# A change to a kernel

A Trainium2 kernel in raw Bass. Each change is traced through the code before it is run; then its result is given, and at the end why.

## The inputs

From the reference program:

~~~python
D_MODEL = 1024
BATCH = 1
SEQ = 512
DEPTH = 2
GRID_W = 64
CTX_LEN = 256
HEAD_DIM = 64
N_HEADS_A = 8
N_KV_A = 2
N_HEADS_B = 8
N_HEADS_C = 8
N_KV_C = 2
MIX_WIDTH = HEAD_DIM * (N_HEADS_A + N_HEADS_B + N_HEADS_C)
Q_BLOCK = 128
NB_ROWS = 8
NB_COLS = 16
WINDOW = 128
ROPE_THETA = 10000.0
EPS = 1e-6
IN_SIZES = (
    N_HEADS_A * HEAD_DIM, N_KV_A * HEAD_DIM, N_KV_A * HEAD_DIM,
    N_HEADS_B * HEAD_DIM, N_HEADS_B * HEAD_DIM, N_HEADS_B * HEAD_DIM,
    N_HEADS_C * HEAD_DIM, N_KV_C * HEAD_DIM, N_KV_C * HEAD_DIM,
    MIX_WIDTH,
)
IN_WIDTH = sum(IN_SIZES)
N_EVEN = (DEPTH + 1) // 2
N_ODD = DEPTH // 2
RNN_WIDTH = D_MODEL // 2
LRU_HEADS = 8
LRU_HEAD_DIM = RNN_WIDTH // LRU_HEADS
LRU_CONV = 4
LRU_C = 8.0
LRU_A_MIN = 0.9
LRU_A_MAX = 0.999
HYENA_WIDTH = D_MODEL // 2
HYENA_ORDER = 2
HYENA_SHORT_CONV = 3
FILTER_EMB = 33
FILTER_HIDDEN = 64
HYENA_DECAY_TARGET = 1e-2
HYENA_FAST_PCT = 0.3
HYENA_SLOW_PCT = 1.5
HYENA_SHIFT = 0.05
CONF_KERNEL = 31
N_MOD = 6
def setup_inputs(seed=0):
    out = dict(first_inputs(seed))
    for name, value in second_inputs(seed + 1).items():
        if name != "x":
            out[name + "_2"] = value
    return out
def setup_inputs(seed=0):
    import zlib
    import numpy as np
    out = dict(_drawn_inputs(seed))
    spreads = {}
    factors = {'q_norm_a': 8.0,
     'k_norm_a': 8.0,
     'rpb_b': 8.0,
     'sink_c': 8.0,
     'conv_a_b_2': 3.457,
     'lru_br_2': 64.0,
     'lru_bi_2': 38.52,
     'conv_b_b_2': 7.634,
     'cf_b1_2': 8.0,
     'cf_dw_b_2': 8.0,
     'cf_ln_g_2': 2.8,
     'cf_ln_b_2': 33.04,
     'cf_b2_2': 24.26,
     'norm2_g_2': 2.72}
    for name, (base, spread) in spreads.items():
        noise = np.random.default_rng([zlib.crc32(name.encode()), seed]).standard_normal(out[name].shape)
        drawn = base * np.exp(spread * noise) if base else spread * noise
        out[name] = __import__('jax').numpy.asarray(drawn.astype(out[name].dtype))
    for name, factor in factors.items():
        out[name] = (out[name] * factor).astype(out[name].dtype)
    return out
~~~

## The kernel

This version passes the check below. Parts that the changes do not touch are left out, as marked.

~~~python
import numpy as np
import concourse.bass as bass
from concourse import mybir
from contextlib import ExitStack
P = 128
D = 1024
KT = D // P
N = 512
NC = 256
NA = N + NC
TT = N // P
DEPTH = 2
HD = 64
GRID_W = 64
ROWS = N // GRID_W
N_EXPERTS = 16
CAP = 2 * N // N_EXPERTS
EPS = 1e-6
RING = 4
RING_MORE = 2
UNIT = 2048
MASKED = -1e30
PAIRS = [("B", j) for j in range(4)] + [("A", j) for j in range(4)] + [("C", j) for j in range(4)]
LRU_BEFORE = [0, 3, 5, 8]
HYENA_UNITS = ["window", "dft_in", "dft_out"]
TAPS = ROWS - 1
# ... lines 27 to 51 left out
NEAR_FROM = {0: 0, 1: 64, 2: 192, 3: 320, 6: 384}
BIAS_N = 6 * P
MOD_UNITS = 4
FIRST_STEPS = 2
# ... lines 56 to 59 left out
MODS_DONE = [sum(MOD_ROWS[x][0] <= g for x, _ in MOD_OPS) for g in range(4)]
ROW_DONE = [sum(x <= row for x, _ in MOD_OPS) for row in range(len(MOD_ROWS))]
STEPS = [6 * len(PAIRS), TT * len(PAIRS)]
SECOND_VECTORS = 3
def mod_step(x):
# ... lines 65 to 71 stand in the diff
        return [("mm", i, what, part, k) for part in range(parts) for k in range(KT)]
    def by_tokens(tiles):
        return [("vt", i, t, k) for t in tiles for k in range(KT)]
    if kind == "B":
        out = through("k", 2) + through("q", parts) + through("v", 2)
# ... lines 77 to 88 left out
    if kind == "C":
        return out + gates[:KT] + [("rope_q", i)] + gates[KT:] if parts == 2 else out + gates + [("rope_q", i)]
    if parts == 2:
        return out + gates[:KT] + [("norm_q", i)] + gates[KT:] + [("rope_q", i)]
    return out + [("norm_q", i)] + gates + [("rope_q", i)]
def weight(item):
# ... lines 95 to 111 stand in the diff
            at = min(int(done * tiles / total), tiles - 1)
            done += weight(item)
            if item[0].startswith(("norm_", "rope_")):
                least = min(at + (before is not None and before >= at), tiles - 1)
            at = max(at, least)
            before = at
# ... lines 118 to 124 stand in the diff
        if n >= 0:
            order.append(("T", n))
            at = n + (STEPS[0] if layer else 0)
# ... lines 128 to 134 stand in the diff
            order.append(("E", n + 1))
        if layer == 0 and n == MODS_SECOND:
            order.append(("vectors", 1))
        order += todo
        if n >= 0:
            if not slots[n]:
                order.append(("clock", 2))
            order.append(("O", n))
    return steps, order
MODS_SECOND = 7 * 6 - 1
def unit_order():
    first = [("ada", 0, u) for u in range(MOD_UNITS * FIRST_STEPS)]
# ... lines 147 to 153 stand in the diff
    first += [("w_in_2", 0, u) for u in range(10)]
    first += [(table, 0, 0) for table in HYENA_UNITS]
    first += [("w_out_2", 0, u) for u in range(4)]
    second = [("cf_w1", 0, u) for u in range(8)] + [("cf_w2", 0, u) for u in range(4)]
    return first, second
PRODUCTS = [(1, "X"), (2, "Z"), (6, "X"), (5, "Y"), (7, "X"), (3, "Y"), (4, "X")]
OUT_TILES = 6
SQUARES_BEFORE = {"attention": [KT, 2 * KT], "even": 4 * KT}
class Count:
# ... lines 163 to 165 left out
        self.seen = {}
# ... lines 167 to 169 left out
    def next(self, name, k=1):
        self.seen[name] = self.seen.get(name, 0) + k
        return self.value(self.seen[name], self.per.get(name, 0))
# ... lines 173 to 181 left out
    def next_unit(self, k=1):
        self.units += k
        return self.units - 1
    def next_pj(self):
        self.pj_bank = 1 - self.pj_bank
        self.pj += 1
        return self.use_pj(self.pj_bank)
# ... lines 189 to 210 left out
def build(nc, A):
# ... lines 212 to 215 left out
    first_units, second_units = unit_order()
    MOE_UNITS = 24
    MOE_PAIRS = N_EXPERTS // 2
    MOE_ALL = MOE_UNITS * MOE_PAIRS
    MOE_RING = 16
# ... lines 221 to 224 left out
    with ExitStack() as ctx:
        def sb(name, shape):
            return ctx.enter_context(nc.sbuf_tensor(name, shape, F))
        def pb(name, shape):
            return ctx.enter_context(nc.psum_tensor(name, shape, F))
        W = sb("W", [P, RING + RING_MORE, UNIT])
        MODV = W[:, RING, :].rearrange("p (c k) -> p c k", c=2)
        MODW = W[:, RING + 1, :].rearrange("p (s k) -> p s k", s=2)
        XC = sb("XC", [P, KT, NA])
        HT = sb("HT", [P, KT, NA])
# ... lines 235 to 243 left out
        ARENA_N = 24000
        ARENA_AND_RS = sb("ARENA", [P, ARENA_N + NA])
        ARENA = ARENA_AND_RS[:, 0:ARENA_N]
        RS = ARENA_AND_RS[:, ARENA_N:]
        BIG = [pb(f"BIG{s}", [P, 1024]) for s in range(2)]
        PT = pb("PT", [P, 1024])
        PJ = [pb(f"PJ{s}", [P, 512]) for s in range(2)]
        MODP = PJ[1]
        def const(name, a=0, n=None):
            n = n if n is not None else dict(CONSTS)[name]
            return CONST[:, COFF[name] + a:COFF[name] + a + n]
# ... lines 255 to 275 left out
        at = Arena()
        U = at(12, NA)
        Q_AT = at.at
        Q = at(2, NA)
        K = at(2, NA)
        V = at(2, 7, P)
        SQT = at(NA)
        GATE_T = at(NA)
        SG = at(2, NA)
# ... lines 285 to 287 left out
        ROPE_AT = at.at
# ... lines 289 to 291 left out
        at = Arena()
# ... lines 293 to 301 left out
        LT = at(NA)
# ... lines 303 to 309 left out
        at.at = lru_start
# ... lines 311 to 320 left out
        at.at = hyena_tail
# ... lines 322 to 330 left out
        FILT_W = FILT_W3[0:65, :].rearrange("p (o w n) -> p o w n", o=2, w=2)
# ... lines 332 to 337 left out
        at = Arena()
        CU = at(KT, N)
        CY = at(KT, N)
# ... lines 341 to 343 left out
        at = Arena()
        HTOK = at(TT, D)
        XS = at(KT, P)
        HX = at(D)
# ... lines 348 to 353 left out
        PROBS = at(TT, N_EXPERTS)
        SLOT = at(TT, N_EXPERTS + 2)
        MAX8 = at(8)
        SMALL = at(16)
# ... lines 358 to 361 left out
        at.at = conformer_end
# ... lines 363 to 380 left out
        def sem(name):
            return ctx.enter_context(nc.semaphore(name))
        consts_loaded = sem("consts_loaded")
        x_loaded = sem("x_loaded")
        ctx2_loaded = sem("ctx2_loaded")
        unit_loaded = [sem(f"unit_loaded{s}") for s in range(RING)]
# ... lines 387 to 397 left out
        rs_ready = sem("rs_ready")
        h_scaled = sem("h_scaled")
        h_ready = sem("h_ready")
        qk_squared = sem("qk_squared")
        qk_rs = sem("qk_rs")
# ... lines 403 to 408 stand in the diff
        max_ready = sem("max_ready")
        probs_exp = sem("probs_exp")
        probs_scaled = sem("probs_scaled")
        t_filled = sem("t_filled")
# ... lines 413 to 418 left out
        o_read = sem("o_read")
# ... lines 420 to 463 left out
        probs_ready = sem("probs_ready")
        slots_ready = sem("slots_ready")
        logits_exp = sem("logits_exp")
        onehot_ready = sem("onehot_ready")
# ... lines 468 to 473 stand in the diff
            return TOKEN_SUMS[:, x, 0:OUT_TILES * n].rearrange("p (k n) -> p k n", n=n)
        def weight_sum(pair, x):
            if pair == 0:
                return FIRST_WEIGHT_SUMS[:, x, :]
# ... lines 478 to 506 left out
        def by_columns(tokens):
            return tokens.rearrange("p (r c) -> p c r", c=GRID_W)
# ... lines 509 to 514 left out
        def token_tile(t):
            first = t // 2 + 2 * P * (t % 2)
            return slice(first, first + 2 * P - 1, 2)
        block = ctx.enter_context(nc.Block())
# ... lines 519 to 521 left out
        def _(sp):
# ... lines 523 to 579 left out
            for u in range(len(second_units)):
                n = ring_base[0] + u
                before = moe_base[0] + MOE_ALL - (MOE_RING - u if u < RING else RING - u)
# ... lines 583 to 590 left out
        def _(pool):
# ... lines 592 to 597 left out
            def load_mod_rows(x):
                if x >= 2:
                    pool.wait_ge(mod_made, ROW_DONE[x - 2])
                pool.dma_start(MODW[:, x % 2, :], A["mod_rows"][x]).then_inc(mod_loaded[x % 2], 16)
            def load_mod_vectors(which):
                if which == 1:
                    pool.wait_ge(mod_made, MODS_DONE[1])
                pool.dma_start(MODV, A["mod_vectors"][which]).then_inc(mod_vectors_loaded, 16)
            def free_at(x):
                return max(mod_step(y) for y, (row, _) in enumerate(MOD_OPS) if row == x)
# ... lines 608 to 613 stand in the diff
            for layer in range(DEPTH):
                pool.dma_start(ROUTER[:, layer * KT * N_EXPERTS:(layer + 1) * KT * N_EXPERTS], A["router"][layer]).then_inc(router_loaded, 16)
# ... lines 616 to 623 stand in the diff
                else:
                    load_mod_vectors(1)
            pool.wait_ge(h_scaled, 4 * KT)
            pool.dma_start(XC[:, :, N:NA], A["ctx2"]).then_inc(ctx2_loaded, 16)
            pool.wait_ge(mod_made, len(MOD_OPS))
            pool.dma_start(W[:, RING, :], A["lru"]).then_inc(lru_w_loaded, 16)
            pool.dma_start(W[:, RING + 1, :], A["filt_w3"]).then_inc(filt_w_loaded, 16)
            pool.wait_ge(h_ready, KT * 6)
            pool.dma_start(FSMALL, A["filt_small"]).then_inc(hyena_loaded, 16)
        @block.tensor
        def _(pe):
            me = Count()
            unit = {"n": 0, "open": 0}
            def mm(out, lhsT, rhs, start, stop, skip=False):
                ins = pe.matmul(out, lhsT, rhs, start=start, stop=stop, skip_group_check=skip)
                if unit["open"]:
                    assert not (start and stop)
                    ins.then_inc(unit_used, unit["open"])
                    unit["open"] = 0
                return ins
            def next_unit():
                n = unit["n"]
                unit["n"] += 1
                pe.wait_ge(unit_loaded[n % RING], 16 * (n // RING + 1))
                return W[:, n % RING, :]
            def unit_done():
                unit["open"] += 1
# ... lines 651 to 742 left out
            def next_pj():
                use = me.next_pj()
                if use[1]:
                    pe.wait_ge(pj_free[use[0]], use[1])
                return use
            def attention(layer):
                steps, order = schedule(layer)
                nq = NA if layer == 0 else N
                k_ready, q_ready, v_ready, raw_use, buf_of, weights = {}, {}, {}, {}, {}, {}
                units_through = {}
                steps_before = me.steps
# ... lines 754 to 760 stand in the diff
                    if what == "mm":
                        _, i, which, part, k = item
                        if (part, k) == (0, 0) and which in ("k", "q"):
                            weights[which] = next_unit().rearrange("p (k n) -> p k n", k=KT)
                            if which == "k":
# ... lines 766 to 773 left out
                        if which == "k" and i == 0:
                            pe.wait_ge(h_ready, me.next("h_ready"))
                        last = mm(PJ[use[0]][:, 0:b - a], w[:, k, cols], HT[:, k, a:b], k == 0, k == KT - 1)
                        if k == KT - 1:
                            last.then_inc(pj_filled, 1)
                            raw_use[which, i] = use
                            if PAIRS[i][0] == "B":
# ... lines 781 to 786 stand in the diff
                            use = next_pj()
                        last = mm(PJ[use[0]][:, t % 4 * P:t % 4 * P + P], HT[:, k, t * P:t * P + P],
                                  weights["k"][:, k, P:2 * P], k == 0, k == KT - 1)
                        if k == KT - 1 and t in (3, 5):
                            last.then_inc(pj_filled, 1)
                        if k == KT - 1 and t == 5:
                            unit_done()
# ... lines 794 to 805 stand in the diff
                        pe.wait_ge(qk_squared, me.next("qk_squared"))
                        for a, b in ((0, N), (N, NA if what == "norm_k" else nq)):
                            if b > a:
                                use = next_pj()
                                pe.matmul(PJ[use[0]][:, 0:b - a], const("blk"), SQT[:, a:b],
                                          start=True, stop=True).then_inc(pj_filled, 1)
                    elif what.startswith("rope_"):
                        if PAIRS[x][0] == "A":
                            pe.wait_ge(qk_normed, me.next("qk_normed"))
                        else:
                            raw = raw_use[what[5:], x]
                            pe.wait_ge(pj_free[raw[0]], raw[1] + 1)
                        src = K[:, kv % 2, 0:N] if what == "rope_k" else Q[:, x % 2, 0:N]
                        use = next_pj()
                        pe.matmul(PJ[use[0]][:, 0:N], const("rot"), src, start=True, stop=True)\
                            .then_inc(pj_filled, 1)
# ... lines 822 to 827 left out
                    elif what == "S":
# ... lines 829 to 841 left out
                        if t < TT and kind == "B":
                            starts = [NEAR_FROM[tile] for tile in NEAR_TILES[t]]
                            pieces = [(starts[0], 2 * P)] if starts[1] == starts[0] + P else [(y, P) for y in starts]
                            for y, (start, width) in enumerate(pieces):
                                for h in range(2):
                                    rows = slice(HD * h, HD * h + HD)
# ... lines 848 to 850 left out
                        elif t < TT:
                            a, b = (0, TT) if kind == "A" else (max(t - 1, 0), min(t + 1, TT - 1) + 1)
                            for h in range(2):
                                rows = slice(HD * h, HD * h + HD)
                                pe.matmul(BIG[h][:, N - (b - a) * P:N], Q[rows, i % 2, t * P:t * P + P],
                                          keys[rows, a * P:b * P], start=True, stop=True)
                        for h in range(2):
                            rows = slice(HD * h, HD * h + HD)
                            pe.matmul(BIG[h][:, N:NA], Q[rows, i % 2, t * P:t * P + P], keys[rows, N:NA],
                                      start=True, stop=True).then_inc(scores_filled, 1)
                    elif what in ("T", "T2"):
                        i, t = steps[x]
                        tiles = prob_tiles(PAIRS[i][0], t)
# ... lines 864 to 880 left out
                    elif what == "O":
# ... lines 882 to 889 left out
                        tiles = key_tiles(kind, t)
# ... lines 891 to 1025 left out
                                                    HY[:, c, token_tile(2 * half + t)], const("ident"))
# ... lines 1027 to 1126 left out
            def experts(layer):
# ... lines 1128 to 1198 left out
                def expert_pair(done, last_pair):
# ... lines 1200 to 1244 left out
                    for t in range(TT):
                        ins = pe.transpose(PT[:, t * P:t * P + P],
# ... lines 1247 to 1262 left out
                    for f in range(KT):
                        ins = pe.transpose(PT[:, f * P:f * P + P], HX[:, of_tile(f)], const("ident"))
# ... lines 1265 to 1327 left out
        def _(act):
# ... lines 1329 to 1346 left out
            def root_of_mean(n, summed=False):
                if not summed:
                    k_use = me.next_big()
                    act.wait_ge(big_filled, me.fills(k_use))
                    act.activation(RS[:, 0:n], BIG[k_use % 2][:, 0:n], ACT.Copy).then_inc(big_free[k_use % 2], 1)
                k_use = me.next_big()
                act.wait_ge(big_filled, me.fills(k_use))
                act.activation(RS[:, 0:n], BIG[k_use % 2][:, 0:n], ACT.Ln, bias=EPSC[:, 0:1],
                               scale=1.0 / (D if summed else 32 * D))\
                    .then_inc(big_free[k_use % 2], 1)
                act.wait_ge(big_free[k_use % 2], me.over(k_use))
                act.activation(RS[:, 0:n], RS[:, 0:n], ACT.Exp, scale=-0.5).then_inc(rs_ready, 1)
            def shift_all(n, shift):
                for c, (a, b) in enumerate(((0, N), (N, n))):
                    for k in range(KT if b > a else 0):
                        act.wait_ge(h_scaled, me.next("h_scaled"))
                        act.activation(HT[:, k, a:b], HT[:, k, a:b], ACT.Identity, bias=shift(k, c)).then_inc(h_ready, 1)
            def attention(layer):
# ... lines 1365 to 1371 stand in the diff
                        _, i, which, part, k = item
                        if which == "k" and (part, k) == (0, 0):
                            kv += 1
                        if k == 0:
                            use = me.next_pj()
# ... lines 1377 to 1381 left out
                        act.wait_ge(pj_filled, use[2])
                        src = PJ[use[0]][:, 0:b - a]
                        if which == "g":
                            act.activation(GATE_T[:, a:b], src, ACT.Tanh, scale=0.5).then_inc(gate_tanh, 1)
                            continue
                        dst = {"k": K[:, kv % 2, :], "q": Q[:, i % 2, :], "v": SQT}[which]
                        scale = HD ** -0.5 if which == "q" and kind != "A" else 1.0
                        out = dst[:, a:b]
                        if kind == "B" and part == 0:
                            out, src = out.rearrange("p (c r) -> p c r", r=ROWS), by_columns(src)
                        act.activation(out, src, ACT.Copy, scale=scale).then_inc(pj_free[use[0]], 1)
                        if kind == "A" and b == n:
                            if which == "q" and j == 0:
# ... lines 1395 to 1400 stand in the diff
                    elif what == "v_tokens":
                        me.next_pj()
                        me.next_pj()
                    elif what.startswith("norm_"):
                        n = NA if what == "norm_k" else nq
                        scale, bias = (1.0 / HD, 0) if what == "norm_k" else (1.0, 1)
                        for a, b in ((0, N), (N, n)):
                            if b > a:
                                use = me.next_pj()
                                act.wait_ge(pj_filled, use[2])
                                act.activation(SQT[:, a:b], PJ[use[0]][:, 0:b - a], ACT.Ln,
                                               bias=EPSC[:, bias:bias + 1], scale=scale)\
                                    .then_inc(pj_free[use[0]], 1)
                        act.wait_ge(pj_free[use[0]], use[1] + 1)
# ... lines 1415 to 1421 stand in the diff
                            me.next("qk_normed")
                    elif what.startswith("rope_"):
                        me.next_pj()
                    elif what == "E":
                        i, t = steps[x]
# ... lines 1427 to 1453 left out
            def square(raw):
                k_use, dst, n = raw
                act.wait_ge(pj_free[k_use[0]], k_use[1] + 1)
                act.activation(SQT[:, 0:n], dst[:, 0:n], ACT.Square).then_inc(qk_squared, 1)
                act.preload_act_table_set("natural_log_exp_and_others")
# ... lines 1459 to 1559 left out
            def conformer():
# ... lines 1561 to 1591 left out
                uses = list(range(me.big, me.big + KT))
# ... lines 1593 to 1669 left out
        def _(dve):
# ... lines 1671 to 1690 left out
            def add_squares(n, m, before):
                if m >= 2:
                    dve.wait_ge(squares, before + m)
                    ins = dve.tensor_tensor(HT[:, m - 1, 0:n], HT[:, m - 1, 0:n], HT[:, m - 2, 0:n], ALU.add)
# ... lines 1695 to 1698 left out
            def norm(n, weight, group, scale_chunk, dst, done, summed=False):
# ... lines 1700 to 1705 left out
                for c in range(2 if n > N else 1):
                    a, b = (0, N) if c == 0 else (N, NA)
                    for k in range(KT):
                        factor = COEF[:, c * KT + k:c * KT + k + 1] if group is not None else weight[:, k:k + 1]
                        dve.scalar_tensor_tensor(dst[:, k, a:b], XC[:, k, a:b], factor, RS[:, a:b],
                                                 ALU.mult, ALU.mult).then_inc(done, 1)
            def add_gated(n, gates, before, tiles=range(KT)):
                for m in tiles:
                    k_use = me.next_big()
                    dve.wait_ge(big_filled, me.fills(k_use))
                    for c in range(2 if n > N else 1):
                        a, b = (0, N) if c == 0 else (N, NA)
                        ins = dve.scalar_tensor_tensor(XC[:, m, a:b], BIG[k_use % 2][:, a:b], gates(m, c),
# ... lines 1719 to 1728 stand in the diff
                        _, i, which, part, k = item
                        if which == "k" and (part, k) == (0, 0):
                            kv += 1
                        if k == 0:
                            use = me.next_pj()
                        if k == KT - 1 and which == "g":
                            a, b = (0, N) if part == 0 else (N, NA)
                            dve.wait_ge(gate_tanh, me.next("gate_tanh"))
                            dve.scalar_tensor_tensor(SG[:, i % 2, a:b], GATE_T[:, a:b], 1.0,
                                                     PJ[use[0]][:, 0:b - a], ALU.add, ALU.mult)\
                                .then_inc(pj_free[use[0]], 1)
                    elif what == "vt":
                        if item[2] in (0, 4) and item[3] == 0:
# ... lines 1742 to 1750 stand in the diff
                        dve.wait_ge(qk_rs, me.next("qk_rs"))
                        dst, n, w = (K[:, kv % 2, :], NA, "kn") if what == "norm_k" else (Q[:, x % 2, :], nq, "qn")
                        dve.scalar_tensor_tensor(dst[:, 0:n], dst[:, 0:n], vec(w, layer), SQT[:, 0:n],
                                                 ALU.mult, ALU.mult).then_inc(qk_normed, 1)
                        dve.wait_ge(qk_normed, me.next("qk_normed"))
                    elif what.startswith("rope_"):
                        dst = K[:, kv % 2, 0:N] if what == "rope_k" else Q[:, x % 2, 0:N]
                        use = me.next_pj()
                        dve.wait_ge(pj_filled, use[2])
# ... lines 1760 to 1762 left out
                        dve.tensor_tensor(ROPE_T, PJ[use[0]][:, 0:N], const("sin"), ALU.mult)\
                            .then_inc(pj_free[use[0]], 1)
                        link(dve.tensor_tensor(dst, dst, const("cos"), ALU.mult))
                        dve.wait_ge(pj_free[use[0]], use[1] + 1)
                        dve.tensor_tensor(dst, dst, ROPE_T, ALU.add).then_inc(qk_roped, 1)
# ... lines 1768 to 1798 left out
                dve.wait_ge(o_read, me.steps)
                outputs_from_products(layer, nq)
            def weight_sums_of(layer, pair):
                at = out_units[layer] + 2 * pair
                for n in (at, at + 1):
                    dve.wait_ge(unit_loaded[n % RING], 16 * (n // RING + 1))
# ... lines 1805 to 1808 left out
                dve.tensor_tensor(s2, s1, a[:, 0:half], ALU.subtract).then_inc(weight_sums, 1)
                dve.wait_ge(weight_sums, me.next("weight_sums"))
                dve.tensor_tensor(s3, a[:, 0:half], b[:, 0:half], ALU.subtract)
                dve.tensor_tensor(s4, a[:, half:2 * half], s2, ALU.subtract).then_inc(weight_sums, 1)
                me.next("weight_sums")
            out_units = [first_units.index(("w_out", layer, 0)) for layer in range(DEPTH)]
# ... lines 1815 to 1820 stand in the diff
                        parts = [(n, min(nq, N), 0), (N, nq, 1)] if nq > N else [(n, nq, 0)]
                    for a, b, c in parts:
                        off = n if second else 0
                        ins = dve.scalar_tensor_tensor(XC[:, m, a:b], source[:, a - off:b - off], mod(layer, 2, m, c),
                                                       XC[:, m, a:b], ALU.mult, ALU.add)
                    ins.then_inc(products_read, 1)
                def read(pair, position):
                    m = 2 * pair
                    source = product_banks(me, pair)[PRODUCTS[position][1]]
                    dve.wait_ge(products_filled, products_through(layer, pair, position + 1))
                    if position:
                        dve.wait_ge(products_read, products_through(layer, pair, position))
                    add(m + (position in (3, 4, 6)), position in (2, 3, 4, 5), source)
                    if position in (5, 6):
                        dve.wait_ge(products_read, products_through(layer, pair, position + 1))
                        add_squares(nq, m + position - 5, before)
                early, late = U[:, 0:OUT_TILES, :], U[:, OUT_TILES:, :]
                t1, t2, t3, t4 = (token_sum(x, n) for x in range(4))
# ... lines 1839 to 1852 left out
            def values(kv, part, use, tiles=6):
                dve.wait_ge(pj_filled, use[2])
                a, b = (0, 4) if part == 0 else (4, tiles)
                dve.tensor_copy(V[:, kv % 2, a:b, :].rearrange("p a b -> p (a b)"), PJ[use[0]][:, 0:(b - a) * P])\
                    .then_inc(pj_free[use[0]], 1)
            def maximum(layer, i, h, t, c):
# ... lines 1859 to 1861 left out
                if kind == "B" and t < TT:
# ... lines 1863 to 1865 left out
                    a, _ = score_span(kind, t)
                    ins = dve.tensor_tensor(out[:, a:N], out[:, a:N],
# ... lines 1868 to 1883 left out
            def convolve(dst, raw, n, taps, weight, bias):
                link(dve.tensor_scalar(dst, raw[:, 0:n], weight(0), bias, ALU.mult, ALU.add))
                for j in range(1, taps):
                    ins = dve.scalar_tensor_tensor(dst, raw[:, j:j + n], weight(j), dst, ALU.mult, ALU.add)
# ... lines 1888 to 1890 left out
            def even_layer():
# ... lines 1892 to 1943 left out
                def lru_scans(t):
                    for d in range(2):
# ... lines 1946 to 1948 left out
                        if d == 0:
                            link(dve.tensor_tensor_scan(h[:, N:NA], a[:, N:NA], LT[:, N:NA], 0.0, ALU.mult, ALU.add))
                            ins = dve.tensor_tensor_scan(h[:, 0:N], a[:, 0:N], LT[:, 0:N], h[:, NA - 1:NA],
# ... lines 1952 to 2226 left out
    half = HD // 2
# ... lines 2228 to 2267 left out
def lay_out(x):
# ... lines 2269 to 2305 left out
                   np.cumsum([0, 512, 128, 128, 512, 512, 512, 512, 128, 128])))
    def pair_cols(i):
        kind, j = PAIRS[i]
        base = {"A": 0, "B": 512, "C": 1024}[kind]
        heads = (2 * j, 2 * j + 1) if kind == "B" else (j, j + 4)
# ... lines 2311 to 2321 stand in the diff
            mixed = pair_cols(i)
            own = mixed - {"A": 0, "B": 512, "C": 1024}[kind]
            w_in_units.append(np.concatenate([off["q" + kind] + own, off["gate"] + mixed]))
    out_rows = np.concatenate([pair_cols(i) for i in range(12)])
    order2 = np.concatenate([np.arange(512, 1024), np.arange(512), np.arange(1024, 2560)])
# ... lines 2327 to 2357 left out
    first, second = unit_order()
# ... lines 2359 to 2407 left out
~~~

## The check

Each version is built for the chip and then run in the instruction-level simulator with its race detector on. The run must end, and the outputs must be finite and agree with the reference within bounds. A version can fail by a data race, a semaphore race, a deadlock, NaN or inf, wrong values, a read of memory that it has not written, or a refusal by the build. The simulator fills memory that was never written with NaN and refuses most reads of bytes that still belong to an earlier tile.

## Change 1, to the kernel above

~~~diff
--- before.py
+++ after.py
@@ -65,7 +65,51 @@
     first = sum(g < 2 for g, _ in (MOD_ROWS[y] for y, _ in MOD_OPS))
     late = SECOND_VECTORS if x >= first else 0
     return late + x * (sum(STEPS) - SECOND_VECTORS - 1) // len(MOD_OPS)
+BLOCK_PRODUCTS = [1, 2, 6, 5, 7, 3, 4]
+BLOCK_K = KT // 2
+BLOCK_N = NA // 2
+def by_blocks(i, which, first=0, end=len(BLOCK_PRODUCTS)):
+    return [("block", i, which, position, k) for position in range(first, end) for k in range(BLOCK_K)]
+def inserted_by_blocks(i):
+    kind, j = PAIRS[i]
+    out = []
+    if i == 0:
+        out += [("mm", i, what, part, k) for what in ("k", "v") for part in range(2) for k in range(KT)]
+    elif kind == "B":
+        out += by_blocks(i, "kv")
+    elif kind == "A" and j == 0:
+        out += by_blocks(i, "kv", 0, 6) + [("square", i, "k")] + by_blocks(i, "kv", 6)
+        out += [("next", i), ("v_tokens", i), ("norm_k", i)]
+    elif j == 0:
+        out += by_blocks(i, "kv") + [("next", i), ("v_tokens", i)]
+    if kind == "A":
+        out += by_blocks(i, "qg", 0, 6) + [("square", i, "q")] + by_blocks(i, "qg", 6) + [("norm_q", i)]
+    else:
+        out += by_blocks(i, "qg")
+    out.append(("tanh", i))
+    if i == 0:
+        return out + [("v_tokens", i), ("gate", i)]
+    if j == 0 and kind != "B":
+        out.append(("rope_k", i))
+    return out + [("next", i)] + ([("gate", i), ("v_tokens", i)] if kind == "B" else [("rope_q", i), ("gate", i)])
+def block_slots(i, tiles):
+    todo = inserted_by_blocks(i)
+    early = BLOCK_K if PAIRS[i - 1][0] != "B" else 0
+    room = tiles if PAIRS[i][0] == "B" else tiles - 1
+    total, done, least, before = sum(weight(x) for x in todo[early:]), 0, 0, 0
+    out = [(-1, item) for item in todo[:early]]
+    for item in todo[early:]:
+        at = max(min(int(done * room / total), room - 1), least)
+        done += weight(item)
+        if item[0] == "next":
+            least = before + 1
+            continue
+        out.append((at, item))
+        before = at
+    return out
 def inserted(layer, i):
+    if layer == 0:
+        return inserted_by_blocks(i)
     kind, j = PAIRS[i]
     parts = 2 if layer == 0 else 1
     def through(what, parts):
@@ -95,17 +139,29 @@
     what = item[0]
     if what == "mm":
         return 2 if item[3] == 0 else 1
-    return {"vt": 0.5, "v_tokens": 2.5, "norm_k": 3, "norm_q": 3, "rope_k": 2, "rope_q": 2}[what]
+    return {"block": 1.5, "square": 0, "tanh": 0, "gate": 0, "next": 0, "vt": 0.5, "v_tokens": 2.5, "norm_k": 3, "norm_q": 3, "rope_k": 2, "rope_q": 2}[what]
 def late_transposes(layer, i, t):
     kind = PAIRS[i][0]
     keys = 2 if t >= TT else {"A": 6, "B": 4, "C": min(t + 1, TT - 1) - max(t - 1, 0) + 3}[kind]
     return 2 * keys > 8
+def filler(item):
+    if item[0] == "mm":
+        return item[4] < KT - 1
+    return item[0] == "vt" or item[0] == "block" and item[4] < BLOCK_K - 1
+def begins_unit(item):
+    if item[0] == "mm":
+        return item[2] in ("k", "q") and item[3:] == (0, 0)
+    return item[0] == "block" and item[3:] == (0, 0)
 def schedule(layer):
     tiles = 6 if layer == 0 else TT
     steps = [(i, t) for i in range(len(PAIRS)) for t in range(tiles)]
     last = len(steps) - 1
     slots = {n: [] for n in range(-1, last + 1)}
     for i in range(1, len(PAIRS)):
+        if layer == 0:
+            for at, item in block_slots(i, tiles):
+                slots[(i - 1) * tiles - 1 + at].append(item)
+            continue
         todo = inserted(layer, i)
         total, done, least, before = sum(weight(x) for x in todo), 0, 0, None
         for item in todo:
@@ -118,7 +174,7 @@
             slots[(i - 1) * tiles - 1 + at].append(item)
     order = inserted(layer, 0)
     if layer == 0:
-        order.insert(order.index(("mm", 0, "q", 0, 0)), ("vectors", 0))
+        order.insert(order.index(("block", 0, "qg", 0, 0)), ("vectors", 0))
     for n in range(-1, last + 1):
         if n + 1 <= last:
             order.append(("S", n + 1))
@@ -128,7 +184,7 @@
             order += [("mod", x) for x in range(len(MOD_OPS)) if mod_step(x) == at]
         todo = list(slots[n])
         if n >= 0 and late_transposes(layer, *steps[n]):
-            if todo and todo[0][0] == "mm" and todo[0][4] < KT - 1 or todo and todo[0][0] == "vt":
+            if todo and filler(todo[0]):
                 order.append(todo.pop(0))
             order.append(("T2", n))
         if n + 1 <= last:
@@ -147,7 +203,7 @@
     for layer in range(DEPTH):
         u = 0
         for item in schedule(layer)[1]:
-            if item[0] == "mm" and item[2] in ("k", "q") and item[3:] == (0, 0):
+            if begins_unit(item):
                 first.append(("w_in", layer, u))
                 u += 1
         first += [("w_out", layer, m) for m in range(KT)]
@@ -403,6 +459,10 @@
         qk_normed = sem("qk_normed")
         qk_roped = sem("qk_roped")
         gate_tanh = sem("gate_tanh")
+        gated = sem("gated")
+        token_blocks = sem("token_blocks")
+        weights_added = sem("weights_added")
+        x_again = sem("x_again")
         pj_filled = sem("pj_filled")
         pj_free = [sem("pj_free0"), sem("pj_free1")]
         scores_filled = sem("scores_filled")
@@ -468,6 +528,48 @@
         gates_ready = sem("gates_ready")
         out_ready = sem("out_ready")
         out_stored = sem("out_stored")
+        BLOCK_TOKENS = XC[:, :, :].rearrange("p a b -> p (a b)")\
+            .rearrange("p (x k n) -> p x k n", x=4, n=BLOCK_N)
+        ADDED = ARENA_AND_RS[:, ROPE_AT + N:ROPE_AT + N + 3 * BLOCK_K * P]\
+            .rearrange("p (x k n) -> p x k n", x=3, n=P)
+        def block_uses():
+            units, me, n = [], Count(), -1
+            for item in schedule(0)[1]:
+                what = item[0]
+                if what == "O":
+                    n = item[1] + 1
+                elif what == "mm" and item[4] == 0:
+                    me.next_pj()
+                elif what == "block" and item[4] == 0:
+                    if item[3] == 0:
+                        units.append([])
+                    units[-1].append((me.next_pj()[2], n))
+                elif what == "v_tokens" or what.startswith("norm_"):
+                    me.next_pj()
+                    me.next_pj()
+                elif what.startswith("rope_"):
+                    me.next_pj()
+            return units
+        def block_parts(i, which, dst, src, half):
+            a = half * BLOCK_N
+            if PAIRS[i][0] != "B" or which == "g":
+                return [(dst[:, a:a + BLOCK_N], src[:, 0:BLOCK_N])]
+            rows = BLOCK_N // GRID_W
+            grid = dst[:, 0:N].rearrange("p (c r) -> p c r", r=ROWS)
+            if half == 0:
+                return [(grid[:, :, 0:rows], by_columns(src[:, 0:BLOCK_N]))]
+            n = N - BLOCK_N
+            return [(grid[:, :, rows:ROWS], by_columns(src[:, 0:n])), (dst[:, N:NA], src[:, n:BLOCK_N])]
+        def block_target(i, which, kv, tile):
+            if tile == 0:
+                return which[0], K[:, kv % 2, :] if which == "kv" else Q[:, i % 2, :]
+            if which == "qg":
+                return "g", SG[:, i % 2, :]
+            return "v", raw_values(i)
+        def raw_values(i):
+            return SQT if PAIRS[i][0] == "B" else GATE_T
+        def block_scale(i, which):
+            return HD ** -0.5 if which == "qg" and PAIRS[i][0] != "A" else 1.0
         TOKEN_SUMS = ARENA[:, Q_AT:Q_AT + 4 * OUT_TILES * (NA // 2)].rearrange("p (x n) -> p x n", x=4)
         FIRST_WEIGHT_SUMS = HT[:, 4:8, :]
         def token_sum(x, n):
@@ -608,6 +710,28 @@
             def bias_free_at(n):
                 layer, h = divmod(n, 8)
                 return (STEPS[0] if layer else 0) + (h // 2) * (STEPS[layer] // len(PAIRS)) + TT - 1
+            first_block_unit = first_units.index(("w_in", 0, 1))
+            def weights_of(u):
+                n = first_block_unit + u
+                w = W[:, n % RING, :].rearrange("p (k n) -> p k n", k=KT)
+                return n, [w[:, r * BLOCK_K:r * BLOCK_K + BLOCK_K, c * P:c * P + P] for c in range(2) for r in range(2)]
+            def add_weights(u):
+                n, (a11, a12, a21, a22) = weights_of(u)
+                pool.wait_ge(unit_loaded[n % RING], 16 * (n // RING + 1))
+                if u:
+                    pool.wait_ge(pj_filled, uses[u - 1][3][0])
+                else:
+                    pool.wait_ge(h_scaled, 2 * KT)
+                pool.tensor_tensor(ADDED[:, 0], a21, a22, ALU.add).then_inc(weights_added, 1)
+                pool.wait_ge(weights_added, 4 * u + 1)
+                pool.tensor_tensor(ADDED[:, 1], ADDED[:, 0], a11, ALU.add).then_inc(weights_added, 1)
+                pool.tensor_tensor(a21, a21, a11, ALU.add).then_inc(weights_added, 1)
+            def add_last_weights(u):
+                n, (a11, a12, a21, a22) = weights_of(u)
+                pool.wait_ge(weights_added, 4 * u + 2)
+                if u:
+                    pool.wait_ge(pj_filled, uses[u - 1][5][0])
+                pool.tensor_tensor(ADDED[:, 2], ADDED[:, 1], a12, ALU.add).then_inc(weights_added, 1)
             load_mod_vectors(0)
             for n in range(BIAS_SLOTS):
                 load_bias(n)
@@ -616,8 +740,18 @@
             jobs = [(free_at(x - 2) if x >= 2 else -1, 1, x) for x in range(len(MOD_ROWS))]
             jobs += [(bias_free_at(n - BIAS_SLOTS), 0, n) for n in range(BIAS_SLOTS, 8 * DEPTH)]
             jobs.append((mod_step(MODS_DONE[1] - 1), 2, 0))
+            uses = block_uses()
+            for u in range(len(uses)):
+                jobs.append((uses[u - 1][3][1] if u else -1, 3, 2 * u))
+                jobs.append((uses[u - 1][5][1] if u else -1, 3, 2 * u + 1))
+            jobs.append((uses[-1][6][1], 4, 0))
             for _, what, x in sorted(jobs):
-                if what == 0:
+                if what == 3:
+                    add_weights(x // 2) if x % 2 == 0 else add_last_weights(x // 2)
+                elif what == 4:
+                    pool.wait_ge(pj_filled, uses[-1][6][0])
+                    pool.dma_start(XC[:, :, :], A["x0"]).then_inc(x_again, 16)
+                elif what == 0:
                     load_bias(x)
                 elif what == 1:
                     load_mod_rows(x)
@@ -754,7 +888,7 @@
                 output_in = [0, 0]
                 if layer:
                     me.next("probs_exp", 2)
-                kv = -1
+                kv = block_unit = -1
                 use = None
                 for item in order:
                     what, x = item[0], item[1]
@@ -781,6 +915,46 @@
                                 (k_ready if which == "k" else q_ready)[i] = ("use", use)
                             if which in ("v", "g") and b == (NA if which == "v" else nq):
                                 unit_done()
+                    elif what == "block":
+                        _, i, which, position, k = item
+                        if (position, k) == (0, 0):
+                            block_w = next_unit().rearrange("p (k n) -> p k n", k=KT)
+                            block_unit += 1
+                            if which == "kv":
+                                kv += 1
+                            else:
+                                buf_of[i] = kv % 2
+                        product = BLOCK_PRODUCTS[position]
+                        if k == 0:
+                            use = next_pj()
+                            if product in (6, 7, 3):
+                                pe.wait_ge(weights_added, 4 * block_unit + {6: 2, 7: 3, 3: 4}[product])
+                            if block_unit == 0 and product in (6, 7, 4):
+                                pe.wait_ge(token_blocks, {6: 2, 7: 3, 4: 4}[product])
+                        lower = BLOCK_K + k
+                        if product == 1:
+                            lhsT, rhs = block_w[:, k, 0:P], HT[:, k, 0:BLOCK_N]
+                        elif product == 2:
+                            lhsT, rhs = block_w[:, lower, 0:P], HT[:, lower, 0:BLOCK_N]
+                        elif product == 3:
+                            lhsT, rhs = ADDED[:, 2, k, :], HT[:, lower, BLOCK_N:NA]
+                        elif product == 4:
+                            lhsT, rhs = block_w[:, lower, P:2 * P], BLOCK_TOKENS[:, 3, k, :]
+                        elif product == 7:
+                            lhsT, rhs = block_w[:, k, P:2 * P], BLOCK_TOKENS[:, 2, k, :]
+                        else:
+                            lhsT, rhs = ADDED[:, product - 5, k, :], BLOCK_TOKENS[:, product - 5, k, :]
+                        last = mm(PJ[use[0]][:, 0:BLOCK_N], lhsT, rhs, k == 0 and product in (1, 2, 5),
+                                  k == BLOCK_K - 1, skip=product in (6, 7, 3, 4))
+                        if k == BLOCK_K - 1:
+                            last.then_inc(pj_filled, 1)
+                            if product == 3:
+                                raw_use[which[0], i] = use
+                                if PAIRS[i][0] == "B":
+                                    (k_ready if which == "kv" else q_ready)[i] = ("use", use)
+                            if product == 4:
+                                raw_use[which[1], i] = use
+                                unit_done()
                     elif what == "vt":
                         _, i, t, k = item
                         if k == 0 and t % 4 == 0:
@@ -794,12 +968,13 @@
                             v_ready[i] = use
                     elif what == "v_tokens":
                         pe.wait_ge(pj_free[raw_use["v", x][0]], raw_use["v", x][1] + 1)
-                        for tiles in (range(4), (4, 5, 6)):
+                        near = PAIRS[x][0] == "B"
+                        for tiles in (range(4), range(4, 7 if near else 6)):
                             use = next_pj()
                             for t in tiles:
-                                token = NEAR_FROM[t] if t in NEAR_FROM else t * P
+                                token = NEAR_FROM[t] if near and t in NEAR_FROM else t * P
                                 last = pe.transpose(PJ[use[0]][:, t % 4 * P:t % 4 * P + P],
-                                                    SQT[:, token:token + P], const("ident"))
+                                                    raw_values(x)[:, token:token + P], const("ident"))
                             last.then_inc(pj_filled, 1)
                         v_ready[x] = use
                     elif what.startswith("norm_"):
@@ -1365,7 +1540,8 @@
                 steps, order = schedule(layer)
                 nq = NA if layer == 0 else N
                 kv = -1
-                waiting = None
+                waiting, raw_use, outputs = None, {}, 0
+                TILES = nq // P
                 for item in order:
                     what, x = item[0], item[1]
                     if what == "mm":
@@ -1395,6 +1571,48 @@
                                 waiting = (use, dst, n)
                             else:
                                 square((use, dst, n))
+                    elif what == "block":
+                        _, i, which, position, k = item
+                        if which == "kv" and (position, k) == (0, 0):
+                            kv += 1
+                        if k == 0:
+                            use = me.next_pj()
+                        product = BLOCK_PRODUCTS[position]
+                        if k < BLOCK_K - 1:
+                            continue
+                        if product == 4:
+                            use_of_gates = use
+                        if product == 3:
+                            raw_use[which[0], i] = use
+                        if product not in (1, 6, 5, 4):
+                            continue
+                        tile, half = {1: (0, 0), 6: (0, 1), 5: (1, 1), 4: (1, 0)}[product]
+                        of, dst = block_target(i, which, kv, tile)
+                        if product == 5:
+                            if of == "g" and i >= 2:
+                                assert outputs >= (i - 1) * TILES
+                                act.wait_ge(o_read, (i - 1) * TILES)
+                            if of == "v" and PAIRS[i][0] != "B":
+                                act.wait_ge(gated, me.seen["gated"])
+                        act.wait_ge(pj_filled, use[2])
+                        scale = -1.0 if tile else block_scale(i, which)
+                        for out, src in block_parts(i, of, dst, PJ[use[0]], half):
+                            ins = act.activation(out, src, ACT.Copy, scale=scale)
+                        ins.then_inc(pj_free[use[0]], 1)
+                    elif what == "square":
+                        _, i, which = item
+                        if me.seen.get("qk_normed"):
+                            act.wait_ge(qk_normed, me.seen["qk_normed"])
+                        square((raw_use[which, i], K[:, kv % 2, :] if which == "k" else Q[:, i % 2, :], NA))
+                    elif what == "tanh":
+                        act.wait_ge(pj_free[use_of_gates[0]], use_of_gates[1] + 1)
+                        if me.seen.get("gated"):
+                            act.wait_ge(gated, me.seen["gated"])
+                        act.activation(GATE_T, SG[:, x % 2, :], ACT.Tanh, scale=0.5).then_inc(gate_tanh, 1)
+                    elif what == "gate":
+                        me.next("gated")
+                    elif what == "O":
+                        outputs += 1
                     elif what == "vt":
                         if item[2] in (0, 4) and item[3] == 0:
                             me.next_pj()
@@ -1415,7 +1633,7 @@
                         act.activation(SQT[:, 0:n], SQT[:, 0:n], ACT.Exp, scale=-0.5).then_inc(qk_rs, 1)
                         if what == "norm_q":
                             act.preload_act_table(ACT.Tanh)
-                        if what == "norm_k":
+                        if what == "norm_k" and layer:
                             act.wait_ge(qk_normed, me.next("qk_normed"))
                             square(waiting)
                         else:
@@ -1719,10 +1937,24 @@
                                                        XC[:, m, a:b], ALU.mult, ALU.add)
                     ins.then_inc(big_free[k_use % 2], 1)
                     add_squares(n, m, before)
+            def block_tokens():
+                dve.wait_ge(h_ready, 2 * KT)
+                b11, b12 = HT[:, 0:BLOCK_K, 0:BLOCK_N], HT[:, 0:BLOCK_K, BLOCK_N:NA]
+                b21, b22 = HT[:, BLOCK_K:KT, 0:BLOCK_N], HT[:, BLOCK_K:KT, BLOCK_N:NA]
+                t1, t2, t3, t4 = (BLOCK_TOKENS[:, x] for x in range(4))
+                dve.tensor_tensor(t1, b11, b12, ALU.subtract).then_inc(token_blocks, 1)
+                dve.wait_ge(token_blocks, 1)
+                dve.scalar_tensor_tensor(t2, b22, -1.0, t1, ALU.mult, ALU.subtract).then_inc(token_blocks, 1)
+                dve.tensor_tensor(t3, b22, b12, ALU.subtract).then_inc(token_blocks, 1)
+                dve.wait_ge(token_blocks, 2)
+                dve.scalar_tensor_tensor(t4, t2, -1.0, b21, ALU.mult, ALU.subtract).then_inc(token_blocks, 1)
             def attention(layer):
                 steps, order = schedule(layer)
                 nq = NA if layer == 0 else N
                 kv = -1
+                use = None
+                if layer == 0:
+                    block_tokens()
                 for item in order:
                     what, x = item[0], item[1]
                     if what == "mm":
@@ -1742,9 +1974,32 @@
                             use = me.next_pj()
                         if item[2] in (3, 5) and item[3] == KT - 1:
                             values(kv, item[2] // 4, use)
+                    elif what == "block":
+                        _, i, which, position, k = item
+                        if which == "kv" and (position, k) == (0, 0):
+                            kv += 1
+                        if k == 0:
+                            before, use = use, me.next_pj()
+                        product = BLOCK_PRODUCTS[position]
+                        if k < BLOCK_K - 1 or product not in (2, 7, 3):
+                            continue
+                        tile, half = {2: (0, 0), 7: (1, 1), 3: (0, 1)}[product]
+                        of, dst = block_target(i, which, kv, tile)
+                        if product in (2, 7):
+                            dve.wait_ge(pj_free[before[0]], before[1] + 1)
+                        dve.wait_ge(pj_filled, use[2])
+                        scale = -1.0 if tile else block_scale(i, which)
+                        for out, src in block_parts(i, of, dst, PJ[use[0]], half):
+                            ins = dve.scalar_tensor_tensor(out, src, scale, out, ALU.mult, ALU.add)
+                        ins.then_inc(pj_free[use[0]], 1)
+                    elif what == "gate":
+                        dve.wait_ge(gate_tanh, me.next("gate_tanh"))
+                        dve.scalar_tensor_tensor(SG[:, x % 2, :], GATE_T, 1.0, SG[:, x % 2, :],
+                                                 ALU.add, ALU.mult).then_inc(gated, 1)
+                        dve.wait_ge(gated, me.next("gated"))
                     elif what == "v_tokens":
                         values(kv, 0, me.next_pj())
-                        values(kv, 1, me.next_pj(), 7)
+                        values(kv, 1, me.next_pj(), 7 if PAIRS[x][0] == "B" else 6)
                     elif what.startswith("norm_"):
                         for _ in range(2 if what == "norm_k" or layer == 0 else 1):
                             me.next_pj()
@@ -1815,6 +2070,8 @@
             def outputs_from_products(layer, nq):
                 n = nq // 2
                 before = SQUARES_BEFORE["attention"][layer]
+                if layer == 0:
+                    dve.wait_ge(x_again, 16)
                 def add(m, second, source):
                     parts = [(0, n, 0)]
                     if second:
@@ -2311,11 +2568,11 @@
         return np.concatenate([base + h * HD + np.arange(HD) for h in heads])
     w_in_units = []
     for item in schedule(0)[1]:
-        if item[0] != "mm" or item[2] not in ("k", "q") or item[3:] != (0, 0):
+        if not begins_unit(item):
             continue
         _, i, what, _, _ = item
         kind, j = PAIRS[i]
-        if what == "k":
+        if what in ("k", "kv"):
             a = j * P if kind == "B" else 0
             w_in_units.append(np.concatenate([off["k" + kind] + a + np.arange(P), off["v" + kind] + a + np.arange(P)]))
         else:
~~~

### Trace

1. The hunks, in order.
- Schedule: layer 0 becomes seven block products per unit, except pair 0's k and v, which stay `mm` (`BLOCK_K`=4, `BLOCK_N`=384), with `block_slots`, `filler` and `begins_unit`.
- Four semaphores are added: `gated`, `token_blocks`, `weights_added`, `x_again`.
- Views: `BLOCK_TOKENS` over XC, and `ADDED` at `ROPE_AT + N`, 1536 columns.
- Pool: weight sums and a reload of XC from `A["x0"]`.
- PE: block matmuls in PJ, and changed `v_tokens`.
- ACT: copies, square, tanh, an O counter.
- DVE: token sums, in-place adds, gate, and a wait on `x_again`.
- Host: unit layout through `begins_unit`.

2. Is the algebra right? With S=a21+a22, `ADDED` holds S, S+a11 and S+a11+a12, and a21 becomes a21+a11. Tokens are t1=b11-b12, t2=-b22-t1, t3=b22-b12, t4=-t2-b21.
- C12 = P1+P6+P5+P3 = a11b12+a12b22.
- P1+P6+P7+P5 = -(a21b12+a22b22), and scale -1.0 gives C22.
- P1+P6+P7+P4 = -(a21b11+a22b21), negated to C21.
- C11 = P1+P2.

All four are right. Tile 0 takes `block_scale` in both its copy and its add.

3. Do the products accumulate in the right banks? The order 1,2,6,5,7,3,4 with alternating banks puts 1,6,7,4 in X and 2,5,3 in Y. Start is set for 1, 2 and 5 only. The Trainium skill's PSUM page says a matmul without the first flag adds where the bit is set. Product 1 sets columns 0:384 in X and product 5 does so in Y. Inside a unit only `square` intervenes, and it takes no PJ. One output is 384*4 = 1536 bytes, inside a 2 KiB bank.

4. Can PE overwrite an unread partial sum? `next_pj` waits for `pj_free` of the previous use. ACT increments for 1,6,5,4 and DVE for 2,7,3, one per use. Before adding, DVE waits for `before` on 2 and 7. For 3, the copy of product 6 finished before PE could issue 7 into X, and DVE has already waited for the fill of 7.

5. Weight sums, unit u. Pool raises `weights_added` to 4u+1, waits for it, then makes 4u+2 and 4u+3, and later 4u+4. PE waits for 4u+2 before 6 (so 5 is covered too), 4u+3 before 7, 4u+4 before 3. For u=1, pool rewrites `ADDED` 0 and 1 after position 3 (product 5) of u=0, which follows product 6. `ADDED` 2 waits for position 5, product 3. In-place a21 does not touch a11, a12 or a22. Ring reuse follows a PE matmul issued after the wait for 4u+4, so pool's reads are over. Both SBUF inputs are fp32 and legal on pool.

6. Does `block_uses` count as PE does? mm at k=0 takes one, a block at k=0 one, `v_tokens` two, norms two (NA wide), rope one. PE takes the same. Units before attention are outside `pj` as far as printed; the MOD lines using PJ[1] are left out.

7. Can pool's job order deadlock? A unit's first sums have the key of the previous unit's position 3, its last sum that of position 5. Jobs with an equal key and types 0 to 2 come first, and wait for mods or bias reads that precede `todo` in that loop. Slot 0 is keyed -1, which is only earlier. x sorts 2u-1 before 2u, so the last sum of u-1 precedes the first of u. No cycle is visible; the wait in `load_bias` is not printed.

8. XC is overwritten: 4*4*384 = 6144 = 8*768. DVE waits `h_ready` 16, so ACT has seen all 16 `h_scaled` and the norm has finished reading XC. t2 waits for t1, and t4 for t2. PE waits 2, 3, 4 before 6, 7, 4 of unit 0. The reload waits for the last product 4, and DVE waits `x_again` 16 before its first add. The shape and contents of `x0` are not printed.

9. `ADDED` may run into RS. `h_scaled` 16 means RS has been read. The allocations around `ROPE_AT` are left out, so the overlap and the bound cannot be formed.

10. Does the ACT assertion hold? It needs product 5's slot to be at least one past the pair's first. For i=5: 41 weight after 4 early items, 16.5 done, int(16.5*5/41)=2. For C with j≥1: int(16.5*5/38)=2. Units with kv first are later still. Outputs there are (i-1)*6-1+2, above (i-1)*6. The `o_read` wait then protects SG.

11. Late slots. For B pairs, the last block is at 5, so `next` puts gate and v_tokens at 6, slot 6i-1, before O(6i). The next pair's slot 0 is the same list, appended afterwards, and `early` is 0 after B. For A and C, rope_q lands at 5, slot 6i-2, before S(6i). The early product 1 of pair i+1 follows in that list.

12. Q, K and V reuse. Early product 1 writes Q[i%2] (for C0, K[kv%2]) in slot 6i-8, after S(6i-7), the last one of pair i-2. PE completes in order, and ACT waits for its fill. For A0 the last kv item is int(40.5*5/96.5)=2, so v_tokens is at 3, after the old V reader. For C0 it is int(34.5*5/84.5)=2, again 3.

13. SQT and GATE_T. B puts raw v in SQT; A0 and C0 put it in GATE_T after waiting on `gated`. Their v_tokens read GATE_T before tanh overwrites it, and ACT meets later `pj_filled` values first. The A0 square of K waits for product 3; later squares wait on `qk_normed`. Tanh waits for product 4 and the previous gate; the gate waits for tanh.

14. B layout: half 0 has 6 rows, [p,64,6]. Half 1 has 2 rows (128 columns), plus 256 context columns from 128:384. Shapes match. Tiles 4,5 for A and C are tokens 512 and 640; `values` copies 2 tiles there, 7-4=3 for B.

15. HT also holds `FIRST_WEIGHT_SUMS`. The wait before it is written in layer 0 is left out. Block items of pair 11 end at slot 64 (at 4 or 5), so a write tied to late steps would be ordered. The printed lines show no earlier write.

16. Weighing: no fault is established. The riskiest new access is XC used for token sums and then restored; `pool.wait_ge(pj_filled, uses[-1][6][0])` and `dve.wait_ge(x_again, 16)` close it. The remaining risk lies in the arena span of `ADDED` and the unprinted weight-sum timing. The expected result is a pass.

Verdict before the run: it passes the check (chance of passing: 79 in 100).

### Result

The version passed the check.

## Why change 1 passed

A near version deadlocked:

~~~text
DeadlockException: Deadlock detected!
simulate(): machine quiescent with 59 timeline(s) still parked — deadlock:
  core 0 I-1084: parked on SemWait { wait: SyncWait { sync_type: semaphore, id: 144, ant_name: Some("weights_added"), wait_mode: sem_ge_imm, wait_value: Some(5), wait_reg: None }, receive_overhead_ns: 35 }
  core 0 I-12017: parked on SemWait { wait: SyncWait { sync_type: semaphore, id: 148, ant_name: Some("scores_filled"), wait_mode: sem_ge_imm, wait_value: Some(3), wait_reg: None }, receive_overhead_ns: 7 }
[cut]
~~~

From that version to this one:

~~~diff
--- before.py
+++ after.py
@@ -463,4 +463,5 @@
         token_blocks = sem("token_blocks")
         weights_added = sem("weights_added")
+        x_again = sem("x_again")
         pj_filled = sem("pj_filled")
         pj_free = [sem("pj_free0"), sem("pj_free1")]
@@ -742,15 +743,13 @@
             uses = block_uses()
             for u in range(len(uses)):
-                jobs.append((uses[u - 1][3][1] if u else -1, 3, u))
-                jobs.append((uses[u - 1][5][1] if u else -1, 4, u))
-            jobs.append((uses[-1][6][1], 5, 0))
+                jobs.append((uses[u - 1][3][1] if u else -1, 3, 2 * u))
+                jobs.append((uses[u - 1][5][1] if u else -1, 3, 2 * u + 1))
+            jobs.append((uses[-1][6][1], 4, 0))
             for _, what, x in sorted(jobs):
                 if what == 3:
-                    add_weights(x)
+                    add_weights(x // 2) if x % 2 == 0 else add_last_weights(x // 2)
                 elif what == 4:
-                    add_last_weights(x)
-                elif what == 5:
                     pool.wait_ge(pj_filled, uses[-1][6][0])
-                    pool.dma_start(XC[:, :, :], A["x0"]).then_inc(x_loaded, 16)
+                    pool.dma_start(XC[:, :, :], A["x0"]).then_inc(x_again, 16)
                 elif what == 0:
                     load_bias(x)
@@ -2073,5 +2072,5 @@
                 before = SQUARES_BEFORE["attention"][layer]
                 if layer == 0:
-                    dve.wait_ge(x_loaded, 32)
+                    dve.wait_ge(x_again, 16)
                 def add(m, second, source):
                     parts = [(0, n, 0)]
~~~

The easiest place to break is the order of Pool's jobs. `add_weights(u)` waits for `weights_added` at `4 * u + 1`, so the fourth sum of unit u-1 must come earlier on Pool's own queue.

Unit 0 belongs to pair 0, whose items all precede the first `"O"`, so `uses[0][3][1]` is -1. In the near version the jobs (-1, 3, 1) and (-1, 4, 0) tied on the slot, and the type put `add_weights(1)` ahead of `add_last_weights(0)`. Unit 0 had given 3 increments and the first add of unit 1 made 4. The wait for 5 could then never be met. The message shows just that: `weights_added`, wait value 5. PE's product 3 of unit 0 could pass on that fourth increment although `ADDED[:, 2]` was unwritten; PE would then stop at product 6 of unit 1, which wants 6. The parked `scores_filled` wait is likely a consequence.

Now both kinds have type 3 and are numbered `2 * u` and `2 * u + 1`. At a shared slot the last sums of u-1 (2u-1) sort before the first sums of u (2u), and at unequal slots the use order does it. The rule comes from the code: a cumulative count whose increments and wait are on one queue needs those increments in order ahead of the wait.

The trace in hindsight. The forecast was right. Step 7 decided it: "x sorts 2u-1 before 2u" is exactly the property whose lack made the near version deadlock, though step 16 ranked the reuse of XC as the riskiest place. Step 15 is false: "Block items of pair 11 end at slot 64 (at 4 or 5)". The last block item has int(34.5*5/38) = 4, so its slot is 60-1+4 = 63. Step 3 is false where it says "Inside a unit only `square` intervenes": after pair 0 a unit is spread over several slots, so the S, T and O items of the steps, and any mod items, come between its products too. What holds is that no item taking `next_pj` lies inside a unit. Steps 6, 7, 8, 9 and 15 left points resting on unprinted lines: the uses of PJ[1] through `MODP`, the wait in `load_bias`, the contents of `x0`, the arena span of `ADDED`, and the wait before `FIRST_WEIGHT_SUMS` is written. The pass settles these for the simulator only; nothing was run on a chip.

To carry over. When jobs on one queue are sorted by slot and a job waits on a cumulative semaphore, expand the sort key for the first units and check that ties still put every earlier unit's increments ahead of the wait.
